# A change to a kernel

A Trainium2 kernel in Tile. Each change is traced through the code before it is run; then its result is given, and at the end why.

## The inputs

From the reference program:

~~~python
D_MODEL = 1024
BATCH = 1
SEQ = 256
DEPTH = 2
GRID_W = 64
CTX_LEN = 256
EPS = 1e-6
N_MOD = 6
A_HEADS = 4
A_HEAD_DIM = 128
A_CHUNK = 128
A_WIDTH = A_HEADS * A_HEAD_DIM
B_HEADS = 4
B_DK = 64
B_DV = 128
B_QK = B_HEADS * B_DK
B_V = B_HEADS * B_DV
B_GATE_RANK = 16
B_GATE_TEMP = 16.0
B_CHUNK = 64
B_COLS = 2 * B_QK + 2 * B_V + 2 * B_GATE_RANK
EVEN_IN = 2 * A_WIDTH + B_COLS
EVEN_OUT = A_WIDTH + B_V
C_HEADS = 16
C_NOPE = 64
C_ROPE = 32
C_VDIM = 64
C_Q_RANK = 256
C_KV_RANK = 256
ODD_SPLITS = (C_Q_RANK, C_KV_RANK, C_ROPE)
ODD_IN = C_Q_RANK + C_KV_RANK + C_ROPE
C_OUT = C_HEADS * C_VDIM
C_SCALE = (C_NOPE + C_ROPE) ** -0.5
Q_BLOCK = 128
ROPE_BASE = 10000.0
FF_HIDDEN = 2816
N_EXPERTS = 8
TOP_K = 2
MOE_HIDDEN = 3584
N_EVEN = (DEPTH + 1) // 2
N_ODD = DEPTH // 2
kernel_name = 'hybrid_dit_gmlp_gla_mla_moe'
~~~

The reference program's inputs, by name, type and shape:

~~~text
x: float32 [1, 256, 1024]
c: float32 [1, 1024]
ctx: float32 [1, 256, 1024]
c_ctx: float32 [1024]
mod_w: float32 [2, 1024, 6144]
mod_b: float32 [2, 6144]
norm_mix_g: float32 [2, 1024]
norm_ffn_g: float32 [2, 1024]
final_g: float32 [1024]
ev_w_in: float32 [1, 1024, 2592]
a_ln_g: float32 [1, 512]
a_ln_b: float32 [1, 512]
a_ws: float32 [1, 4, 128, 128]
a_bs: float32 [1, 4, 128]
b_gate_w: float32 [1, 2, 16, 256]
b_gate_b: float32 [1, 2, 256]
b_norm_g: float32 [1, 128]
ev_w_out: float32 [1, 1024, 1024]
od_w_in: float32 [1, 1024, 544]
c_q_norm_g: float32 [1, 256]
c_w_uq: float32 [1, 256, 1536]
c_kv_norm_g: float32 [1, 256]
c_w_ukv: float32 [1, 256, 2048]
od_w_out: float32 [1, 1024, 1024]
ff_w_gate: float32 [1, 1024, 2816]
ff_w_up: float32 [1, 1024, 2816]
ff_w_down: float32 [1, 2816, 1024]
moe_router: float32 [1, 1024, 8]
moe_w_gate: float32 [1, 8, 1024, 3584]
moe_w_up: float32 [1, 8, 1024, 3584]
moe_w_down: float32 [1, 8, 3584, 1024]
~~~

## The kernel

This version passes the check below. Parts that the changes do not touch are left out, as marked.

~~~python
import numpy as np
from contextlib import ExitStack
import concourse.bass as bass
import concourse.tile as tile
from concourse import mybir
from concourse.masks import make_identity
from concourse._compat import with_exitstack
F = mybir.dt.float32
R = mybir.dt.float32r
I32 = mybir.dt.int32
AF = mybir.ActivationFunctionType
OP = mybir.AluOpType
AX = mybir.AxisListType
P = 128
D = 1024
T = 512
NCTX = 256
KD = D // P
EPS = 1e-6
FF = 2816
E = 8
HID = 3584
HEADS = 16
SCALE = 96.0 ** -0.5
BIG = 1.0e4
C_MODB = 0
C_NMIX = 96
C_NFFN = 112
C_C = 128
C_CCTX = 136
C_FIN = 144
C_GATEB = 152
C_BNORM = 156
C_QN = 157
C_KVN = 159
NCOL = 161
STREAMS = ((0, slice(0, NCTX)), (1, slice(NCTX, T)))
LAT = ((1, slice(0, T - NCTX)),)
@with_exitstack
def hybrid_kernel(ctx: ExitStack, tc: tile.TileContext, A, out, dbg=None, stop=None):
    nc = tc.nc
    v, s, g, pe, sy = nc.vector, nc.scalar, nc.gpsimd, nc.tensor, nc.sync
    cp = ctx.enter_context(tc.tile_pool(name="cp", bufs=1))
    sp = ctx.enter_context(tc.tile_pool(name="sp", bufs=4))
    pools = {"c": cp, "h": ctx.enter_context(tc.tile_pool(name="h", bufs=8))}
    def phase(psum, **tags):
        if "stack" in pools:
            pools["stack"].close()
        st = pools["stack"] = ExitStack()
        for tag, n in psum.items():
            pools[tag] = st.enter_context(tc.tile_pool(name="p_" + tag, bufs=n, space=bass.MemoryType.PSUM))
        for tag, n in tags.items():
            pools[tag] = st.enter_context(tc.tile_pool(name="p_" + tag, bufs=n))
    ctx.callback(lambda: pools["stack"].close())
    def C(shape, name, dt=F):
        return pools["c"].tile(shape, dt, tag=name, name=name)
    def U(name, dt=F, tag="u", n=512):
        return pools[tag].tile([P, n], dt, tag=tag, name=name)
    def HL(name):
        return U(name + "_h", R, "hi", 2048), U(name + "_l", R, "lo", 2048)
    def PS(name, tag="ps"):
        return pools[tag].tile([P, 512], F, tag=tag, name=name)
    def f(t):
        return t.bitcast(F)
    def raw(src, name):
        t = U(name, F, "w", 2048)
        n = 1
        for d in src.shape[1:]:
            n *= d
        tv = t[:, :n]
        if len(src.shape) == 3:
            tv = tv.rearrange("p (k n) -> p k n", k=src.shape[1])
        sy.dma_start(tv, src)
        return t, n
    def piece(src, name):
        t, n = raw(src, name)
        hi, lo = HL(name)
        s.activation(hi[:, :n], t[:, :n], AF.Copy)
        v.tensor_sub(lo[:, :n], t[:, :n], f(hi[:, :n]))
        k = src.shape[1]
        return (hi[:, :n].rearrange("p (k n) -> p k n", k=k),
                lo[:, :n].rearrange("p (k n) -> p k n", k=k))
    def rows(src, k):
        return src.rearrange("(k p) n -> p k n", p=P)
    def split(hi, lo, src):
        s.activation(hi, src, AF.Copy)
        v.tensor_sub(lo, src, f(hi))
    def mm3(o, pairs, start=True, stop=True):
        n = len(pairs)
        for i, (lh, ll, rh, rl) in enumerate(pairs):
            pe.matmul(o, lh, rh, start=start and i == 0, stop=False)
            pe.matmul(o, lh, rl, start=False, stop=False)
            pe.matmul(o, ll, rh, start=False, stop=stop and i == n - 1)
    phase(dict(ps=3, pg=3, px=2), w=3, hi=2, lo=2, u=6, n=16, g=14, ya=4, kz=2, qz=4, sm=2, S=4, e=4)
    cols = C([P, NCOL], "cols")
    sy.dma_start(cols, A["cols"])
    ident = C([P, P], "ident")
# ... lines 98 to 108 left out
    def load_h():
        hs = []
        for k in range(KD):
            t = U(f"h{k}", tag="h")
            sy.dma_start(t, A["hT"][k * P:(k + 1) * P, :])
            hs.append(t)
        return hs
    mc = [C([P, 48, 2], f"mc{l}") for l in range(2)]
# ... lines 117 to 119 left out
        ps = PS(f"mod{l}{G}", "px")
# ... lines 121 to 129 left out
        pt = PS(f"mt{l}{G}", "px")
        for i in range(4):
            pe.transpose(pt[:, i * P:(i + 1) * P], ev[:, i * P:(i + 1) * P], ident)
        src = pt.rearrange("p (i j x) -> p j i x", i=4, j=4)
        b0 = C_MODB + 48 * l + 16 * G
        for st in range(2):
# ... lines 136 to 148 left out
    def step(n=1):
        for _ in range(n):
            while background:
                if next(background[0], "end") != "end":
                    break
                background.pop(0)
    def drain():
        while background:
            step()
    class Rstd:
        def __init__(self, W, n, name, tiles=KD, tag="u", ptag="px", each=False):
            self.W, self.n, self.name, self.tiles, self.tag, self.k, self.each = W, n, name, tiles, tag, 0, each
            self.ps = PS(name + "ss", ptag)
        def add(self, *ts):
            last = self.tiles - 1
            for t in ts:
                q = U(f"{self.name}sq{self.k}", tag=self.tag)
                s.activation(q[:, :self.W], t, AF.Square)
                if self.k == max(0, self.tiles - 3):
                    s.activation(sp.tile([P, 1], F, tag="junk", name=self.name + "junk"), q[:, 0:1], AF.Sqrt)
                if 0 < self.k < last and not self.each:
                    v.tensor_add(q[:, :self.W], q[:, :self.W], self.acc[:, :self.W])
                self.acc = q
                if self.each or self.k >= last - 1:
                    for x in range(self.W // P):
                        c = x + self.k * self.W // P * self.each
                        pe.matmul(self.ps[:, c:c + 1], q[:, x * P:(x + 1) * P], ones[:, 0:1],
                                  start=x == 0 and self.k == (0 if self.each else max(0, last - 1)),
                                  stop=self.k == last and x == self.W // P - 1)
                self.k += 1
        def done(self):
            r = sp.tile([P, 16], F, tag="rstd", name=self.name + "r")
            m = self.W // P * (self.tiles if self.each else 1)
            s.activation(r[:, :m], self.ps[:, :m], AF.Sqrt, bias=epsc, scale=1.0 / self.n)
            v.reciprocal(r[:, :m], r[:, :m])
            return r
    def rstd_cols(tiles, W, n, name, tag="u", each=False):
        acc = Rstd(W, n, name, len(tiles), tag, each=each)
        acc.add(*tiles)
        return acc.done()
    def spread(r, c0, W, name):
        ps = PS(name + "b", "px")
        for x in range(W // P):
            dg = sp.tile([P, P], F, tag="diag", name=f"{name}d{x}")
            v.tensor_scalar(dg, ident, r[:, c0 + x:c0 + x + 1], None, op0=OP.mult)
            pe.matmul(ps[:, x * P:(x + 1) * P], ones, dg, start=True, stop=True)
        return ps
    def rstd_of(tiles, W, n, name, tag="u"):
        return spread(rstd_cols(tiles, W, n, name, tag), 0, W, name)
    def norm_mod(hs, W, streams, a, mcl, sh, name, r):
        r = spread(r, 0, W, name)
        his, los, ts = [], [], []
        def low(k):
            for st, sl in streams:
                v.scalar_tensor_tensor(los[k][:, sl], ts[k][:, sl], mcl[:, sh + k, st:st + 1], f(his[k][:, sl]),
                                       op0=OP.add, op1=OP.subtract)
# ... lines 205 to 217 left out
        return his, los
    def residual(k, ps, mcl, gi, streams, hs):
        for st, sl in streams:
            v.scalar_tensor_tensor(hs[k][:, sl], ps[:, sl], mcl[:, gi + k, st:st + 1], hs[k][:, sl],
                                   op0=OP.mult, op1=OP.add)
    w_in = A["ev_w_in"][0]
    def w_in_piece(c0, n, name):
        return piece(rows(w_in[:, c0:c0 + n], KD), name)
    first = mod_steps(0, 0)
    for _ in range(4):
# ... lines 228 to 230 left out
    for _ in first:
# ... lines 232 to 236 left out
    def proj_T(c0, n, name, pre=None):
        for j in range(0, n, 256):
            m = min(256, n - j)
            wh, wl = pre or w_in_piece(c0 + j, m, f"{name}{j}")
            step(2)
            for cc in range(0, m, P):
                ps = PS(f"{name}ps{j + cc}")
                mm3(ps, [(wh[:, k, cc:cc + P], wl[:, k, cc:cc + P], nh[k], nl[k]) for k in range(KD)])
                yield (j + cc) // P, ps
    def proj_tok(c0, name):
        for j in range(2):
            wh, wl = w_in_piece(c0 + 256 * j, 256, f"{name}{j}")
            step(2)
            for tp in range(2):
                ps = PS(f"{name}ps{j}{tp}")
                for t in range(2):
                    tt = slice((2 * tp + t) * P, (2 * tp + t + 1) * P)
                    o = ps[:, 256 * t:256 * (t + 1)]
                    mm3(o, [(nh[k][:, tt], nl[k][:, tt], wh[:, k], wl[:, k]) for k in range(KD)])
                    yield 2 * tp + t, slice(256 * j, 256 * (j + 1)), o
# ... lines 257 to 285 left out
    for _, ps in proj_T(2464, 128, "gf", wgf):
        s.activation(gft, ps, AF.Copy)
    DP = [(d, p) for d in range(2) for p in range(2)]
    z4, a4 = U("z4", F, "kz", 2048), U("a4", F, "kz", 2048)
    for i, (d, p) in enumerate(DP):
        ps = PS(f"lg{d}{p}", "pg")
# ... lines 292 to 306 left out
    for p, ps in proj_T(1280, 256, "kx", wk):
        kt[p] = U(f"k{p}", tag="g")
        s.activation(kt[p], ps, AF.Copy)
    for p, ps in proj_T(1024, 256, "qx"):
# ... lines 311 to 313 left out
    for t, cc, ps in proj_tok(1536, "vx"):
# ... lines 315 to 318 left out
    for p in range(2):
        ki, S = {}, {}
        for d in range(2):
# ... lines 322 to 330 left out
            decay = sp.tile([P, 8], F, tag="decay", name=f"dec{d}{p}")
# ... lines 332 to 391 left out
    for hd, ps in proj_T(2048, 512, "rx"):
# ... lines 393 to 401 left out
    for t, nm in ((lng, "a_ln_g"), (lnb, "a_ln_b"), (bsb, "a_bs")):
        a = A[nm]
        sy.dma_start(t, bass.AP(tensor=a.tensor, offset=a.offset, ap=[[0, P], [1, 512]]))
# ... lines 405 to 409 left out
    for t, cc, ps in proj_tok(512, "zv"):
# ... lines 411 to 421 left out
    for hd, ps in proj_T(0, 512, "ux"):
# ... lines 423 to 434 left out
    yh, yl = [], []
# ... lines 436 to 439 left out
    if dbg:
        dbg("yh", [f(t) for t in yh])
    def out_proj(w, xh, xl, W, mcl, gi, streams, hs, name, after=None):
        for j in range(4):
            wh, wl = piece(rows(w[:, 256 * j:256 * (j + 1)], KD), f"{name}{j}")
            for cc in range(2):
                ps = PS(f"{name}p{j}{cc}")
                mm3(ps[:, :W], [(wh[:, k, P * cc:P * (cc + 1)], wl[:, k, P * cc:P * (cc + 1)],
                                 xh[k][:, :W], xl[k][:, :W]) for k in range(KD)])
                residual(2 * j + cc, ps, mcl, gi, streams, hs)
                if after:
                    after(2 * j + cc)
# ... lines 452 to 458 left out
    phase(dict(ps=6, px=2), n=16, u=20, pad=14, w=4, hi=3, lo=3)
    def ff_piece(i, which):
        return piece(rows(A["ff_w_" + which][0, :, 256 * i:256 * (i + 1)], KD), f"f{which}{i}")
    pre = [ff_piece(0, "gate"), ff_piece(0, "up")]
    nh, nl = norm_mod(h, T, STREAMS, affn[0], mc[0], 24, "m0", r)
    NF = FF // 256
    def ff_down(i, act):
        wh, wl = piece(A["ff_w_down"][0, 256 * i:256 * (i + 1), :].rearrange("(f p) d -> p f d", p=P), f"fd{i}")
        for k in range(KD):
            ps = PS(f"fdp{i}{k}")
            cc = slice(k * P, (k + 1) * P)
            mm3(ps, [(wh[:, j, cc], wl[:, j, cc], act[j][0], act[j][1]) for j in range(2)])
            residual(k, ps, mc[0], 40, STREAMS, h)
    prev = None
# ... lines 473 to 492 left out
        prev = (i, act)
# ... lines 494 to 501 left out
    phase(dict(ps=3, sc=2, pt=2, px=1), hi=2, lo=2, o=8, u=5, w=3, n=16, vv=9, kh=5, ph=7, pr=4, lr=9)
    hl = [t[:, NCTX:] for t in h]
    NQ = T - NCTX
    w_in1 = A["od_w_in"][0]
    def swap(dst, src):
        for a in range(2):
            g.tensor_copy(dst[..., :, a, :], src[..., :, 1 - a, :])
# ... lines 509 to 536 left out
        res = []
# ... lines 538 to 550 left out
    ps = PS("krp")
# ... lines 552 to 558 left out
    def two(ap):
        return ap[:, None, NCTX:].to_broadcast([ap.shape[0], 2, NQ])
# ... lines 561 to 573 left out
        res = []
# ... lines 575 to 590 left out
    def up_weights(half):
        t, n = raw(rows(A["c_w_ukv"][0, :, 1024 * half:1024 * (half + 1)], 2), f"wkv{half}")
        tv = t.rearrange("p (k h s c) -> p k s h c", k=2, h=8, s=2)
        eh, el = [x.rearrange("p (k s h c) -> p k s h c", k=2, s=2, h=8) for x in HL(f"wkv{half}")]
        for k in range(2):
            s.activation(eh[:, k], tv[:, k], AF.Copy)
            v.tensor_sub(el[:, k], tv[:, k], f(eh[:, k]))
        return eh, el
    def values(half, eh, el):
        vs = []
        for tt in range(4):
            ps = PS(f"vp{half}{tt}")
            sl = slice(tt * P, (tt + 1) * P)
            mm3(ps, [(ckv[k][0][:, sl], ckv[k][1][:, sl], eh[:, k, 1], el[:, k, 1]) for k in range(2)])
            vh, vl = U(f"vh{half}{tt}", R, "vv"), U(f"vl{half}{tt}", R, "vv")
            split(vh, vl, ps)
            vs.append((vh, vl))
        return vs
    def scores(half, pr, Q, eh, el):
        ps = PS(f"kp{half}{pr}")
        mm3(ps, [(eh[:, k, 0, 2 * pr:2 * pr + 2], el[:, k, 0, 2 * pr:2 * pr + 2], ckv[k][0], ckv[k][1])
                 for k in range(2)])
        res = []
        for j in range(2):
            kh, kl = U(f"kh{half}{pr}{j}", R, "kh"), U(f"kl{half}{pr}{j}", R, "kh")
            split(kh[0:64], kl[0:64], ps[64 * j:64 * j + 64])
            g.tensor_copy(kh[64:96], f(krH[64:96]))
            g.tensor_copy(kl[64:96], f(krL[64:96]))
            for qq in range(2):
                q0 = NQ * j + P * qq
                nm = f"{half}{pr}{j}{qq}"
                sc = PS("sc" + nm, "sc")
                mm3(sc, [(Q[0][0:96, q0:q0 + P], Q[1][0:96, q0:q0 + P], kh[0:96], kl[0:96])])
                mx = sp.tile([P, 1], F, tag="mx", name="mx" + nm)
                v.reduce_max(mx, sc, axis=AX.X)
                v.tensor_scalar(mx, mx, -SCALE, None, op0=OP.mult)
                e = U("pr" + nm, tag="pr")
                sm_ = sp.tile([P, 1], F, tag="sum", name="sum" + nm)
                s.activation(e, sc, AF.Exp, bias=mx, scale=SCALE, accum_out=sm_)
                dg = sp.tile([P, P], F, tag="diag", name="dg" + nm)
                v.reciprocal(sm_, sm_)
                v.tensor_scalar(dg, ident, sm_, None, op0=OP.mult)
                res.append((e, dg))
        return res
    def attend(half, pr, probs, vs, oh, ol):
        pts = []
        for j in range(2):
            for xp in range(2):
                nm = f"{half}{pr}{j}{xp}"
                ps = PS("pt" + nm, "pt")
                for x in range(2):
                    for qq in range(2):
                        e, dg = probs[2 * j + qq]
                        c = (2 * xp + x) * P
                        pe.matmul(ps[:, NQ * x + P * qq:NQ * x + P * (qq + 1)], e[:, c:c + P], dg,
                                  start=True, stop=True)
                ph, pl = U("ph" + nm, R, "ph"), U("pl" + nm, R, "ph")
                split(ph, pl, ps)
                for x in range(2):
                    xs = slice(NQ * x, NQ * (x + 1))
                    pts.append((ph[:, xs], pl[:, xs]))
        o = PS(f"o{half}{pr}")
        c = slice(P * pr, P * (pr + 1))
        for j in range(2):
            mm3(o[:, NQ * j:NQ * (j + 1)],
                [(vs[x][0][:, c], vs[x][1][:, c], pts[4 * j + x][0], pts[4 * j + x][1]) for x in range(4)])
        for j in range(2):
            hs = slice(64 * j, 64 * j + 64)
            split(oh[hs], ol[hs], o[hs, NQ * j:NQ * (j + 1)])
    oh, ol = [], []
    for i in range(4):
        a, b = U(f"oTh{i}", R, "o"), U(f"oTl{i}", R, "o")
        for c in range(2):
            oh.append(a[:, NQ * c:NQ * (c + 1)])
            ol.append(b[:, NQ * c:NQ * (c + 1)])
    prev = None
    qs = [queries(half) for half in range(2)]
    for half in range(2):
        eh, el = up_weights(half)
        vs = None
        for pr in range(4):
            probs = scores(half, pr, qs[half][pr], eh, el)
            if prev is not None:
                attend(*prev)
            if vs is None:
                vs = values(half, eh, el)
            prev = (half, pr, probs, vs, oh[4 * half + pr], ol[4 * half + pr])
    attend(*prev)
    rw, rwa = C([P, KD, E], "rw"), C([P, KD, E], "rwa")
    sy.dma_start(rw, A["moe_router"][0].rearrange("(k p) e -> p k e", p=P))
    rws = C([P, E, KD], "rws")
    v.tensor_tensor(rwa, rw, affn[1][:, :, 1:2].to_broadcast([P, KD, E]), op=OP.mult)
    v.tensor_tensor(rws.rearrange("p e k -> p k e"), rw, mc[1][:, 24:32, 1:2].to_broadcast([P, KD, E]), op=OP.mult)
    rwsum = C([P, E], "rwsum")
    v.reduce_sum(rwsum, rws, axis=AX.X)
    psl = PS("rlog", "sc")
    pe.matmul(psl[:, 2 * E:3 * E], ones, rwsum, start=True, stop=True)
    lg0 = C([P, E], "lg0")
    v.tensor_copy(lg0, psl[:, 2 * E:3 * E])
    m1 = Rstd(NQ, D, "m1", ptag="pt")
    def after(k):
        m1.add(hl[k])
    out_proj(A["od_w_out"][0], oh, ol, NQ, mc[1], 16, LAT, hl, "wo1", after)
    for k in range(KD):
        for tt in range(2):
            pe.matmul(psl[:, E * tt:E * (tt + 1)], hl[k][:, tt * P:(tt + 1) * P], rwa[:, k],
                      start=k == tt == 0, stop=k == KD - 1 and tt == 1)
    if dbg:
        dbg("h_mix1", h)
    if stop == "mix1":
        return
    r = m1.done()
    lg = C([P, 2, E], "lg")
    for tt in range(2):
        v.scalar_tensor_tensor(lg[:, tt], psl[:, E * tt:E * (tt + 1)], r[:, tt:tt + 1], lg0, op0=OP.mult, op1=OP.add)
    phase(dict(ps=4, py=2, px=2), x=9, a=7, mt=8, s=7, y=6, pad=1, c=1, hi=3, lo=3, w=6)
    wg, wu, wd = A["moe_w_gate"], A["moe_w_up"], A["moe_w_down"]
    NB = HID // 512
    XC = 32
    def up_piece(w, e, b, half, name):
        src = w[0, e, 512 * half:512 * (half + 1), 512 * b:512 * (b + 1)]
        if len(src.shape) == 3:
            return src.rearrange("a (k p) n -> p (a k) n", p=P)
        return src.rearrange("(k p) n -> p k n", p=P)
    def down_piece(e, r0):
        src = wd[0, e, r0:r0 + 256, :]
        if len(src.shape) == 3:
            return src.rearrange("a (k p) n -> p (a k) n", p=P)
        return src.rearrange("(k p) n -> p k n", p=P)
    def split_piece(t, n, k, name):
        hi, lo = HL(name)
        s.activation(hi[:, :n], t[:, :n], AF.Copy)
        v.tensor_sub(lo[:, :n], t[:, :n], f(hi[:, :n]))
        return [x[:, :n].rearrange("p (k n) -> p k n", k=k) for x in (t, hi, lo)]
    r = spread(r, 0, NQ, "m1")
    mf = []
    for k in range(KD):
        t = U(f"mf{k}", tag="x")
        v.scalar_tensor_tensor(t[:, :NQ], hl[k], affn[1][:, k, 1:2], r[:, :NQ], op0=OP.mult, op1=OP.mult)
        s.activation(t[:, :NQ], t[:, :NQ], AF.Identity, bias=mc[1][:, 24 + k, 1:2])
        mf.append(t)
    def iota_of(shape, name, pattern, base=0, mult=0):
        t = C(shape, name)
        g.iota(t, pattern=pattern, base=base, channel_multiplier=mult, allow_small_or_imprecise_dtypes=True)
        return t
    iota = iota_of([P, 2 * P], "iota", [[1, 2 * P]])
    iotax = iota_of([P, 4, XC], "iotax", [[0, 4], [1, XC]], base=P)
    ie = iota_of([P, E], "ie", [[1, E]])
    pref = iota_of([P, 2, E], "pref", [[0, 2], [-1, E]], base=8)
    tri = C([P, P], "tri")
    g.memset(tri, 1.0)
    g.affine_select(tri, tri, pattern=[[1, P]], compare_op=OP.is_gt, fill=0.0, base=0, channel_multiplier=-1)
    quarter = C([P, 4], "quarter")
    g.memset(quarter, 0.0)
    for q in range(4):
        g.memset(quarter[32 * q:32 * q + 32, q:q + 1], 1.0)
    mth, mtl = [[None] * 2 for _ in range(2)], [[None] * 2 for _ in range(2)]
    for tt in range(2):
        for half in range(2):
            pt = PS(f"mtp{tt}{half}", "px")
            for x in range(4):
                pe.transpose(pt[:, x * P:(x + 1) * P], mf[4 * half + x][:, tt * P:(tt + 1) * P], ident)
            a, b = U(f"mth{tt}{half}", R, "mt"), U(f"mtl{tt}{half}", R, "mt")
            split(a, b, pt)
            mth[half][tt], mtl[half][tt] = a, b
    def bc(x, shape):
        return x.to_broadcast(shape)
    oneh, top = [], []
    for r_ in range(2):
        mx = C([P, 2, 1], f"top{r_}")
        v.reduce_max(mx[:, :, 0], lg, axis=AX.X)
        eq = C([P, 2, E], f"oh{r_}")
        v.tensor_tensor(eq, lg, bc(mx, [P, 2, E]), op=OP.is_equal)
        v.tensor_mul(eq, eq, pref)
        one = C([P, 2, 1], f"first{r_}")
        v.reduce_max(one[:, :, 0], eq, axis=AX.X)
        v.tensor_tensor(eq, pref, bc(one, [P, 2, E]), op=OP.is_equal)
        if r_ == 0:
            v.scalar_tensor_tensor(lg, eq, -3.0e38, lg, op0=OP.mult, op1=OP.add)
        oneh.append(eq)
        top.append(mx)
    sel = C([P, 2, E], "sel")
    v.tensor_add(sel, oneh[0], oneh[1])
    pcnt = ps = PS("rank")
    pe.matmul(ps[:, 0:E], tri, sel[:, 0], start=True, stop=True)
    pe.matmul(ps[:, E:2 * E], tri, sel[:, 1], start=True, stop=False)
    pe.matmul(ps[:, E:2 * E], ones, sel[:, 0], start=False, stop=True)
    pe.matmul(ps[:, 2 * E:3 * E], ones, sel[:, 0], start=True, stop=False)
    pe.matmul(ps[:, 2 * E:3 * E], ones, sel[:, 1], start=False, stop=True)
    rg = C([P, 2, 2, E], "rg")
    rank, gates = rg[:, 0], rg[:, 1]
    v.tensor_scalar(rank, sel, -BIG, BIG, op0=OP.mult, op1=OP.add)
    v.tensor_add(rank, rank, ps[:, :2 * E].rearrange("p (t e) -> p t e", t=2))
    e2 = C([P, 2, 1], "e2")
    v.tensor_sub(e2, top[1], top[0])
    s.activation(e2, e2, AF.Exp)
    w1 = C([P, 2, 1], "w1")
    v.tensor_scalar(w1, e2, 1.0, None, op0=OP.add)
    v.reciprocal(w1, w1)
    v.tensor_mul(e2, e2, w1)
    v.tensor_tensor(gates, oneh[0], bc(w1, [P, 2, E]), op=OP.mult)
    gt2 = C([P, 2, E], "gt2")
    v.tensor_tensor(gt2, oneh[1], bc(e2, [P, 2, E]), op=OP.mult)
    v.tensor_add(gates, gates, gt2)
    def select(rk, gt, s0, name, more=False):
        def one(places, nm):
            st = U(nm + "s", R, "s")
            sl = [st[:, tt * P:(tt + 1) * P] for tt in range(2)]
            pt = PS(nm + "st", "px")
            for tt in range(2):
                v.tensor_scalar(sl[tt], places, rk[tt], None, op0=OP.is_equal)
                pe.transpose(pt[:, tt * P:(tt + 1) * P], f(sl[tt]), ident)
            for tt in range(2):
                pe.matmul(pt[:, NQ:NQ + 1], f(sl[tt]), gt[tt], start=(tt == 0), stop=(tt == 1))
            gs = sp.tile([P, 1], F, tag="gs", name=nm + "gs")
            v.tensor_copy(gs, pt[:, NQ:NQ + 1])
            return sl, pt, gs
        sl, pt, gs = one(iota[:, s0:s0 + P], name)
        slT = U(name + "sT", R, "s")
        v.tensor_copy(slT[:, :NQ], pt[:, :NQ])
        res = dict(sl=sl, slT=slT, gs=gs, name=name, more=more)
        if more:
            sx, pt, gsx = one(iotax.rearrange("p a b -> p (a b)"), name + "x")
            sxT = []
            for q in range(4):
                if q % 2 == 0:
                    t = U(f"{name}sxT{q}", R, "s")
                sxT.append(t[:, NQ * (q % 2):NQ * (q % 2 + 1)])
                v.tensor_scalar(sxT[q], pt[:, :NQ], quarter[:, q:q + 1], None, op0=OP.mult)
            res.update(sx=sx, sxT=sxT, gsx=gsx)
        return res
    def gather(ga):
        name, sl = ga["name"], ga["sl"]
        xh, xl = ga["x"] = [], []
        for half in range(2):
            for src, dst, nm in ((mth, xh, "xh"), (mtl, xl, "xl")):
                ps = PS(f"{name}{nm}p{half}", "px")
                for x in range(4):
                    for tt in range(2):
                        pe.matmul(ps[:, x * P:(x + 1) * P], src[half][tt][:, x * P:(x + 1) * P], sl[tt],
                                  start=(tt == 0), stop=(tt == 1))
                t = U(f"{name}{nm}{half}", R, "x")
                if nm == "xh":
                    s.activation(t, ps, AF.Copy)
                else:
                    v.tensor_copy(t, ps)
                dst.extend(t[:, x * P:(x + 1) * P] for x in range(4))
        if ga["more"]:
            ps = PS(name + "xx", "px")
            for k in range(KD):
                for i in range(4):
                    src = (mth, mtl)[i // 2][k // 4][i % 2]
                    pe.matmul(ps[:, XC * k:XC * (k + 1)], src[:, (k % 4) * P:(k % 4 + 1) * P],
                              ga["sx"][i % 2][:, :XC], start=(i == 0), stop=(i == 3))
            ga["xx"] = U(name + "xxs", tag="x")
            v.tensor_copy(ga["xx"][:, :XC * KD], ps[:, :XC * KD])
        return ga
    def quarters(o, lhs, w, first, last):
        for q in range(4):
            pe.matmul(o[32 * q:32 * q + 32], lhs, w[q], start=first, stop=last)
    def expert(e, ga, between={}):
        (xh, xl), name, more = ga["x"], ga["name"], ga["more"]
        py = [PS(f"{name}y{x}", "py") for x in range(2)]
        if more:
            xx, pyx = ga["xx"], PS(name + "yx")
        def down(b, ah, al, ax):
            for half in range(2):
                raw_, n = raw(down_piece(e, 512 * b + 256 * half), f"{name}d{b}{half}")
                wf, wh, wl = split_piece(raw_, n, 2, f"{name}d{b}{half}")
                for j in range(2):
                    c = 2 * half + j
                    cs = slice(c * P, (c + 1) * P)
                    first, last = b == 0 and c == 0, b == NB - 1 and c == 3
                    for x in range(2):
                        xs = slice(512 * x, 512 * (x + 1))
                        mm3(py[x], [(ah[:, cs], al[:, cs], wh[:, j, xs], wl[:, j, xs])], start=first, stop=last)
                    if more:
                        quarters(pyx[:, :NQ], ax[:, XC * c:XC * (c + 1)],
                                 [wf[:, j, 256 * q:256 * (q + 1)] for q in range(4)], first, last)
        prev = None
        for b in range(NB):
            if b in between:
                between[b]()
            pss = []
            if more:
                px = PS(f"{name}px{b}")
            for i, (w, nm) in enumerate(((wg, "g"), (wu, "u"))):
                ps = PS(f"{name}{nm}p{b}")
                for half in range(2):
                    raw_, n = raw(up_piece(w, e, b, half, nm), f"{name}{nm}{b}{half}")
                    wf, wh, wl = split_piece(raw_, n, 4, f"{name}{nm}{b}{half}")
                    mm3(ps, [(xh[4 * half + k], xl[4 * half + k], wh[:, k], wl[:, k]) for k in range(4)],
                        start=(half == 0), stop=(half == 1))
                    if more:
                        for k in range(4):
                            kk = 4 * half + k
                            quarters(px[:, P * i:P * (i + 1)], xx[:, XC * kk:XC * (kk + 1)],
                                     [wf[:, k, P * q:P * (q + 1)] for q in range(4)], kk == 0, kk == KD - 1)
                pss.append(ps)
            a = U(f"{name}a{b}", tag="a")
            s.activation(a, pss[0], AF.Silu)
            v.tensor_mul(a, a, pss[1])
            ax = None
            if more:
                a2 = U(f"{name}a2{b}", tag="a")
                s.activation(a2[:, :P], px[:, :P], AF.Silu)
                v.tensor_mul(a2[:, :P], a2[:, :P], px[:, P:2 * P])
            if prev is not None:
                down(*prev)
            pt = PS(f"{name}at{b}", "px")
            for x in range(4):
                pe.transpose(pt[:, x * P:(x + 1) * P], a[:, x * P:(x + 1) * P], ident)
            ah, al = U(f"{name}ah{b}", R, "a"), U(f"{name}al{b}", R, "a")
            split(ah, al, pt)
            if more:
                pt = PS(f"{name}xt{b}", "px")
                pe.transpose(pt[:, :P], a2[:, :P], ident)
                ax = U(f"{name}ax{b}", tag="a")
                v.tensor_copy(ax[:, :P], pt[:, :P])
            prev = (b, ah, al, ax)
        down(*prev)
        yh_, yl_ = [], []
        for x in range(2):
            y = U(f"{name}yf{x}", tag="a")
            v.tensor_scalar(y, py[x], ga["gs"], None, op0=OP.mult)
            a, b = U(f"{name}yh{x}", R, "y"), U(f"{name}yl{x}", R, "y")
            split(a, b, y)
            yh_.append(a)
            yl_.append(b)
        if more:
            y = U(f"{name}yfx", tag="a")
            v.tensor_scalar(y[:, :NQ], pyx[:, :NQ], ga["gsx"], None, op0=OP.mult)
            yxh, yxl = U(f"{name}yxh", R, "y"), U(f"{name}yxl", R, "y")
            split(yxh[:, :NQ], yxl[:, :NQ], y[:, :NQ])
        ga["y"] = yh_, yl_
        if more:
            ga["yx"] = yxh, yxl
    def scatter(ga):
        (yh_, yl_), slT, name, more = ga["y"], ga["slT"], ga["name"], ga["more"]
        if more:
            (yxh, yxl), sxT = ga["yx"], ga["sxT"]
        for k in range(KD):
            ps = PS(f"{name}sc{k}", "px")
            cs = slice((k % 4) * P, (k % 4 + 1) * P)
            ops = [(yh_[k // 4][:, cs], slT[:, :NQ]), (yl_[k // 4][:, cs], slT[:, :NQ])]
            if more:
                cx = slice((k % 2) * P, (k % 2 + 1) * P)
                ops += [(yxh[:, cx], sxT[k // 2]), (yxl[:, cx], sxT[k // 2])]
            for i, (l_, r_) in enumerate(ops):
                pe.matmul(ps[:, :NQ], l_, r_, start=(i == 0), stop=(i == len(ops) - 1))
            residual(k, ps, mc[1], 40, LAT, hl)
    def columns(i):
        src, c = (rg, 0) if i == 0 else (rgo, i - 1)
        return [[src[:, x, tt, c:c + 1] for tt in range(2)] for x in range(2)]
    gat = {0: gather(select(*columns(0), 0, "e0"))}
    NO = E - 1
    cnt, key = C([P, E], "cnt"), C([P, E], "key")
    v.tensor_copy(cnt, pcnt[:, 2 * E:3 * E])
    v.scalar_tensor_tensor(key, cnt, 8.0, ie, op0=OP.mult, op1=OP.subtract)
    v.memset(key[:, 0:1], -100.0)
    gtr, pos = C([P, E, E], "gtr"), C([P, E], "pos")
    v.tensor_tensor(gtr, bc(key[:, None, :], [P, E, E]), bc(key[:, :, None], [P, E, E]), op=OP.is_gt)
    v.reduce_sum(pos, gtr, axis=AX.X)
    oho = C([P, NO, E], "oho")
    v.tensor_tensor(oho, bc(pos[:, None, :], [P, NO, E]), bc(ie[:, :NO, None], [P, NO, E]), op=OP.is_equal)
    pick = C([P, NO, E], "pick")
    idx, cnts = C([P, NO], "idx"), C([P, NO], "cnts")
    for src, dst in ((ie, idx), (cnt, cnts)):
        v.tensor_tensor(pick, oho, bc(src[:, None, :], [P, NO, E]), op=OP.mult)
        v.reduce_sum(dst, pick, axis=AX.X)
    idxi = C([P, NO], "idxi", I32)
    v.tensor_copy(idxi, idx)
    rgo = C([P, 2, 2, NO], "rgo")
    for x in range(2):
        for tt in range(2):
            v.tensor_tensor(pick, oho, bc(rg[:, x, tt][:, None, :], [P, NO, E]), op=OP.mult)
            v.reduce_sum(rgo[:, x, tt], pick, axis=AX.X)
    lens, over = C([P, 4], "lens"), C([P, 5], "over")
    v.tensor_copy(lens[:, 0:1], cnt[:, 0:1])
    v.tensor_copy(lens[:, 2:4], cnts[:, 1:3])
    v.tensor_scalar(lens[:, 1:2], cnts[:, 0:1], -float(XC), None, op0=OP.add)
    v.tensor_scalar(over[:, 0:4], lens, float(P), None, op0=OP.is_gt)
    v.reduce_max(over[:, 4:5], over[:, 0:4], axis=AX.X)
    overi = C([P, 5], "overi", I32)
    v.tensor_copy(overi, over)
    for i in range(E):
        if i == 0:
            er = 0
        else:
            er = bass.ds(nc.values_load(idxi[0:1, i - 1:i], engines=(mybir.EngineType.SP,), min_val=1, max_val=E - 1,
                                        skip_runtime_bounds_check_because="it is a sum of one of 1 .. 7"), 1)
        between = {}
        if i:
            between[1] = lambda: scatter(gat[i - 1])
        if i < E - 1:
            def ahead():
                gat[i + 1] = select(*columns(i + 1), 0, f"e{i + 1}", more=(i == 0))
            between[2] = ahead
            between[5] = lambda: gather(gat[i + 1])
        expert(er, gat[i], between)
    scatter(gat[E - 1])
    some = nc.values_load(overi[0:1, 4:5], min_val=0, max_val=1)
    with tc.If(some == 1):
        cre = C([P, 2, 2, 4], "cre")
        cidx = C([P, 4], "cidx", I32)
        v.tensor_copy(cre[:, :, :, 1:4], rgo[:, :, :, 0:3])
        v.tensor_copy(cre[:, :, :, 0:1], rg[:, :, :, 0:1])
        v.tensor_scalar(cre[:, 0, :, 1:2], cre[:, 0, :, 1:2], -float(XC), None, op0=OP.add)
        v.memset(cidx, 0)
        v.tensor_copy(cidx[:, 1:4], idxi[:, 0:3])
        with tc.For_i(0, 4, 1) as i:
            cur = C([P, 2, 2, 1], "cur")
            for x in range(2):
                v.tensor_copy(cur[:, x], cre[:, x, :, bass.ds(i, 1)])
            er = nc.values_load(cidx[0:1, bass.ds(i, 1)], engines=(mybir.EngineType.SP,), min_val=0, max_val=E - 1,
                                skip_runtime_bounds_check_because="it is 0 or a sum of one of 1 .. 7")
            ga = gather(select([cur[:, 0, tt] for tt in range(2)], [cur[:, 1, tt] for tt in range(2)], P, "x"))
            expert(bass.ds(er, 1), ga)
            scatter(ga)
    r = rstd_of(hl, NQ, D, "fin", "x")
    for k in range(KD):
        t = U(f"out{k}", tag="a")
        v.scalar_tensor_tensor(t[:, :NQ], hl[k], cols[:, C_FIN + k:C_FIN + k + 1], r[:, :NQ],
                               op0=OP.mult, op1=OP.mult)
        sy.dma_start(out[k * P:(k + 1) * P, :], t[:, :NQ])
def _rope_table():
    pos = np.arange(T - NCTX)
    inv = (10000.0 ** (-np.arange(0, 16, 2, dtype=np.float32) / np.float32(16))).astype(np.float32)
    tab = np.zeros((64, T), np.float32)
    tab[:32] = 1.0
    for grp, p in enumerate((pos // 64, pos % 64)):
        ang = (p.astype(np.float32)[None, :] * inv[:, None]).astype(np.float32)
        r0 = 16 * grp
# ... lines 1024 to 1028 left out
_DIRECT = ["mod_w", "a_ln_g", "a_ln_b", "a_bs", "b_gate_w", "ev_w_in", "ev_w_out", "od_w_in", "c_w_uq",
           "c_w_ukv", "od_w_out", "ff_w_gate", "ff_w_up", "ff_w_down", "moe_router", "moe_w_gate",
           "moe_w_up", "moe_w_down"]
def _layout(inputs):
    a = {n: np.ascontiguousarray(inputs[n]) for n in _DIRECT}
    a["hT"] = np.ascontiguousarray(np.concatenate([np.asarray(inputs["ctx"])[0].T, np.asarray(inputs["x"])[0].T], axis=1))
    a["wsT"] = np.ascontiguousarray(np.swapaxes(np.asarray(inputs["a_ws"])[0], 1, 2))
    vecs = ["mod_b", "norm_mix_g", "norm_ffn_g", "c", "c_ctx", "final_g", "b_gate_b", "b_norm_g", "c_q_norm_g", "c_kv_norm_g"]
    a["cols"] = np.ascontiguousarray(np.concatenate([np.asarray(inputs[n]).reshape(-1, P) for n in vecs], axis=0).T)
    a["rope"] = _rope_table()
    return a
def kernel(**inputs):
    import concourse.bacc as _bacc
    import concourse.tile as _tile
    from concourse.bass_utils import run_bass_kernel_spmd as _run
    nc = _bacc.Bacc("TRN2", target_bir_lowering=False, num_devices=1)
    arrays, aps = {}, {}
    for name, a in _layout(inputs).items():
        arrays[f"in_{name}_dram"] = a
        aps[name] = nc.dram_tensor(f"in_{name}_dram", a.shape, mybir.dt.from_np(a.dtype), kind="ExternalInput").ap()
    out = nc.dram_tensor("out_0_dram", (D, T - NCTX), F, kind="ExternalOutput").ap()
    with _tile.TileContext(nc) as tc:
        hybrid_kernel(tc, aps, out)
    r = _run(nc, [arrays], core_ids=[0])
# ... lines 1053 to 1055 left out
~~~

## The check

Each version is built for the chip and then run in the instruction-level simulator with its race detector on. The run must end, and the outputs must be finite and agree with the reference within bounds. A version can fail by a data race, a semaphore race, a deadlock, NaN or inf, wrong values, a read of memory that it has not written, or a refusal by the build. The simulator fills memory that was never written with NaN and refuses most reads of bytes that still belong to an earlier tile. Tile gives a tile its slot at its first write; tiles of one tag take their slots in the order in which the code first writes them, while other ready work may be reordered; a deadlock over slots is found when the kernel is built.

## Change 1, to the kernel above

~~~diff
--- before.py
+++ after.py
@@ -688,13 +688,16 @@
     lg0 = C([P, E], "lg0")
     v.tensor_copy(lg0, psl[:, 2 * E:3 * E])
     m1 = Rstd(NQ, D, "m1", ptag="pt")
-    def after(k):
-        m1.add(hl[k])
-    out_proj(A["od_w_out"][0], oh, ol, NQ, mc[1], 16, LAT, hl, "wo1", after)
-    for k in range(KD):
+    def logits(k):
         for tt in range(2):
             pe.matmul(psl[:, E * tt:E * (tt + 1)], hl[k][:, tt * P:(tt + 1) * P], rwa[:, k],
                       start=k == tt == 0, stop=k == KD - 1 and tt == 1)
+    def after(k):
+        m1.add(hl[k])
+        if k:
+            logits(k - 1)
+    out_proj(A["od_w_out"][0], oh, ol, NQ, mc[1], 16, LAT, hl, "wo1", after)
+    logits(KD - 1)
     if dbg:
         dbg("h_mix1", h)
     if stop == "mix1":
@@ -703,10 +706,11 @@
     lg = C([P, 2, E], "lg")
     for tt in range(2):
         v.scalar_tensor_tensor(lg[:, tt], psl[:, E * tt:E * (tt + 1)], r[:, tt:tt + 1], lg0, op0=OP.mult, op1=OP.add)
-    phase(dict(ps=4, py=2, px=2), x=9, a=7, mt=8, s=7, y=6, pad=1, c=1, hi=3, lo=3, w=6)
+    phase(dict(py=2, px=1, pyx=1, pys=1, ps=3), x=9, a=7, mt=8, s=7, y=6, pad=1, c=1, hi=3, lo=3, w=6)
     wg, wu, wd = A["moe_w_gate"], A["moe_w_up"], A["moe_w_down"]
     NB = HID // 512
     XC = 32
+    SC = 64
     def up_piece(w, e, b, half, name):
         src = w[0, e, 512 * half:512 * (half + 1), 512 * b:512 * (b + 1)]
         if len(src.shape) == 3:
@@ -733,8 +737,9 @@
         t = C(shape, name)
         g.iota(t, pattern=pattern, base=base, channel_multiplier=mult, allow_small_or_imprecise_dtypes=True)
         return t
-    iota = iota_of([P, 2 * P], "iota", [[1, 2 * P]])
+    iota = iota_of([P, P], "iota", [[1, P]])
     iotax = iota_of([P, 4, XC], "iotax", [[0, 4], [1, XC]], base=P)
+    iotas = iota_of([P, 2, SC], "iotas", [[0, 2], [1, SC]])
     ie = iota_of([P, E], "ie", [[1, E]])
     pref = iota_of([P, 2, E], "pref", [[0, 2], [-1, E]], base=8)
     tri = C([P, P], "tri")
@@ -792,7 +797,7 @@
     gt2 = C([P, 2, E], "gt2")
     v.tensor_tensor(gt2, oneh[1], bc(e2, [P, 2, E]), op=OP.mult)
     v.tensor_add(gates, gates, gt2)
-    def select(rk, gt, s0, name, more=False):
+    def select(rk, gt, name, kind="full"):
         def one(places, nm):
             st = U(nm + "s", R, "s")
             sl = [st[:, tt * P:(tt + 1) * P] for tt in range(2)]
@@ -805,10 +810,12 @@
             gs = sp.tile([P, 1], F, tag="gs", name=nm + "gs")
             v.tensor_copy(gs, pt[:, NQ:NQ + 1])
             return sl, pt, gs
-        sl, pt, gs = one(iota[:, s0:s0 + P], name)
+        short = kind == "short"
+        sl, pt, gs = one(iotas.rearrange("p a b -> p (a b)") if short else iota, name)
         slT = U(name + "sT", R, "s")
         v.tensor_copy(slT[:, :NQ], pt[:, :NQ])
-        res = dict(sl=sl, slT=slT, gs=gs, name=name, more=more)
+        more = kind == "more"
+        res = dict(sl=sl, slT=slT, gs=gs, name=name, more=more, short=short)
         if more:
             sx, pt, gsx = one(iotax.rearrange("p a b -> p (a b)"), name + "x")
             sxT = []
@@ -821,6 +828,19 @@
         return res
     def gather(ga):
         name, sl = ga["name"], ga["sl"]
+        def plain(sel_, n):
+            ps = PS(name + "xp", "px")
+            for k in range(KD):
+                for i in range(4):
+                    src = (mth, mtl)[i // 2][k // 4][i % 2]
+                    pe.matmul(ps[:, n * k:n * (k + 1)], src[:, (k % 4) * P:(k % 4 + 1) * P],
+                              sel_[i % 2][:, :n], start=(i == 0), stop=(i == 3))
+            t = U(name + "xx", tag="x")
+            v.tensor_copy(t[:, :n * KD], ps[:, :n * KD])
+            return t
+        if ga["short"]:
+            ga["xx"] = plain(sl, SC)
+            return ga
         xh, xl = ga["x"] = [], []
         for half in range(2):
             for src, dst, nm in ((mth, xh, "xh"), (mtl, xl, "xl")):
@@ -836,23 +856,59 @@
                     v.tensor_copy(t, ps)
                 dst.extend(t[:, x * P:(x + 1) * P] for x in range(4))
         if ga["more"]:
-            ps = PS(name + "xx", "px")
-            for k in range(KD):
-                for i in range(4):
-                    src = (mth, mtl)[i // 2][k // 4][i % 2]
-                    pe.matmul(ps[:, XC * k:XC * (k + 1)], src[:, (k % 4) * P:(k % 4 + 1) * P],
-                              ga["sx"][i % 2][:, :XC], start=(i == 0), stop=(i == 3))
-            ga["xx"] = U(name + "xxs", tag="x")
-            v.tensor_copy(ga["xx"][:, :XC * KD], ps[:, :XC * KD])
+            ga["xx"] = plain(ga["sx"], XC)
         return ga
     def quarters(o, lhs, w, first, last):
         for q in range(4):
             pe.matmul(o[32 * q:32 * q + 32], lhs, w[q], start=first, stop=last)
-    def expert(e, ga, between={}):
+    def short_expert(e, ga):
+        xx, name = ga["xx"], ga["name"]
+        py = PS(name + "y", "pys")
+        def halves(o, lhs, w, n, first, last):
+            for q in range(2):
+                pe.matmul(o[SC * q:SC * (q + 1)], lhs, w[:, n * q:n * (q + 1)], start=first, stop=last)
+        def down(b, at):
+            for half in range(2):
+                t, n = raw(down_piece(e, 512 * b + 256 * half), f"{name}d{b}{half}")
+                wf = t.rearrange("p (k n) -> p k n", k=2)
+                for j in range(2):
+                    c = 2 * half + j
+                    halves(py, at[:, P * j + SC * half:P * j + SC * (half + 1)], wf[:, j], 512,
+                           b == 0 and c == 0, b == NB - 1 and c == 3)
+        prev = None
+        for b in range(NB):
+            ps = PS(f"{name}p{b}")
+            for i, (w, nm) in enumerate(((wg, "g"), (wu, "u"))):
+                for half in range(2):
+                    t, n = raw(up_piece(w, e, b, half, nm), f"{name}{nm}{b}{half}")
+                    wf = t.rearrange("p (k n) -> p k n", k=4)
+                    for k in range(4):
+                        kk = 4 * half + k
+                        halves(ps[:, 256 * i:256 * (i + 1)], xx[:, SC * kk:SC * (kk + 1)], wf[:, k], 256,
+                               kk == 0, kk == KD - 1)
+            a = U(f"{name}a{b}", tag="a")
+            s.activation(a[:, :256], ps[:, :256], AF.Silu)
+            v.tensor_mul(a[:, :256], a[:, :256], ps[:, 256:])
+            if prev is not None:
+                down(*prev)
+            pt = PS(f"{name}at{b}", "px")
+            for j in range(2):
+                pe.transpose(pt[:, j * P:(j + 1) * P], a[:, j * P:(j + 1) * P], ident)
+            at = U(f"{name}t{b}", tag="a")
+            v.tensor_copy(at[:, :256], pt[:, :256])
+            prev = (b, at)
+            yield
+        down(*prev)
+        y = U(f"{name}yf", tag="a")
+        v.tensor_scalar(y, py, ga["gs"], None, op0=OP.mult)
+        ga["y"] = U(f"{name}yh", R, "y"), U(f"{name}yl", R, "y")
+        split(*ga["y"], y)
+        yield
+    def expert(e, ga):
         (xh, xl), name, more = ga["x"], ga["name"], ga["more"]
         py = [PS(f"{name}y{x}", "py") for x in range(2)]
         if more:
-            xx, pyx = ga["xx"], PS(name + "yx")
+            xx, pyx = ga["xx"], PS(name + "yx", "pyx")
         def down(b, ah, al, ax):
             for half in range(2):
                 raw_, n = raw(down_piece(e, 512 * b + 256 * half), f"{name}d{b}{half}")
@@ -869,8 +925,6 @@
                                  [wf[:, j, 256 * q:256 * (q + 1)] for q in range(4)], first, last)
         prev = None
         for b in range(NB):
-            if b in between:
-                between[b]()
             pss = []
             if more:
                 px = PS(f"{name}px{b}")
@@ -908,6 +962,7 @@
                 ax = U(f"{name}ax{b}", tag="a")
                 v.tensor_copy(ax[:, :P], pt[:, :P])
             prev = (b, ah, al, ax)
+            yield
         down(*prev)
         yh_, yl_ = [], []
         for x in range(2):
@@ -925,14 +980,19 @@
         ga["y"] = yh_, yl_
         if more:
             ga["yx"] = yxh, yxl
+        yield
     def scatter(ga):
-        (yh_, yl_), slT, name, more = ga["y"], ga["slT"], ga["name"], ga["more"]
+        (yh_, yl_), slT, name, more, short = ga["y"], ga["slT"], ga["name"], ga["more"], ga["short"]
         if more:
             (yxh, yxl), sxT = ga["yx"], ga["sxT"]
         for k in range(KD):
             ps = PS(f"{name}sc{k}", "px")
             cs = slice((k % 4) * P, (k % 4 + 1) * P)
-            ops = [(yh_[k // 4][:, cs], slT[:, :NQ]), (yl_[k // 4][:, cs], slT[:, :NQ])]
+            if short:
+                hs = slice(SC * (k // 4), SC * (k // 4 + 1))
+                ops = [(yh_[hs, cs], slT[hs, :NQ]), (yl_[hs, cs], slT[hs, :NQ])]
+            else:
+                ops = [(yh_[k // 4][:, cs], slT[:, :NQ]), (yl_[k // 4][:, cs], slT[:, :NQ])]
             if more:
                 cx = slice((k % 2) * P, (k % 2 + 1) * P)
                 ops += [(yxh[:, cx], sxT[k // 2]), (yxl[:, cx], sxT[k // 2])]
@@ -942,7 +1002,10 @@
     def columns(i):
         src, c = (rg, 0) if i == 0 else (rgo, i - 1)
         return [[src[:, x, tt, c:c + 1] for tt in range(2)] for x in range(2)]
-    gat = {0: gather(select(*columns(0), 0, "e0"))}
+    PLAN = [[(0, "full")], [(1, "more"), (7, "short")], [(2, "full")], [(6, "short")], [(3, "full")],
+            [(4, "full")], [(5, "short")]]
+    PLACES = dict(full=P, more=P + XC, short=SC)
+    gat = {0: gather(select(*columns(0), "e0"))}
     NO = E - 1
     cnt, key = C([P, E], "cnt"), C([P, E], "key")
     v.tensor_copy(cnt, pcnt[:, 2 * E:3 * E])
@@ -965,48 +1028,58 @@
         for tt in range(2):
             v.tensor_tensor(pick, oho, bc(rg[:, x, tt][:, None, :], [P, NO, E]), op=OP.mult)
             v.reduce_sum(rgo[:, x, tt], pick, axis=AX.X)
-    lens, over = C([P, 4], "lens"), C([P, 5], "over")
-    v.tensor_copy(lens[:, 0:1], cnt[:, 0:1])
-    v.tensor_copy(lens[:, 2:4], cnts[:, 1:3])
-    v.tensor_scalar(lens[:, 1:2], cnts[:, 0:1], -float(XC), None, op0=OP.add)
-    v.tensor_scalar(over[:, 0:4], lens, float(P), None, op0=OP.is_gt)
-    v.reduce_max(over[:, 4:5], over[:, 0:4], axis=AX.X)
-    overi = C([P, 5], "overi", I32)
+    over = C([P, E + 1], "over")
+    v.tensor_copy(over[:, 0:1], cnt[:, 0:1])
+    v.tensor_copy(over[:, 1:E], cnts)
+    for i, kind in sum(PLAN, []):
+        v.tensor_scalar(over[:, i:i + 1], over[:, i:i + 1], float(PLACES[kind]), None, op0=OP.is_gt)
+    v.reduce_max(over[:, E:E + 1], over[:, 0:E], axis=AX.X)
+    overi = C([P, E + 1], "overi", I32)
     v.tensor_copy(overi, over)
-    for i in range(E):
+    def place(i):
         if i == 0:
-            er = 0
-        else:
-            er = bass.ds(nc.values_load(idxi[0:1, i - 1:i], engines=(mybir.EngineType.SP,), min_val=1, max_val=E - 1,
-                                        skip_runtime_bounds_check_because="it is a sum of one of 1 .. 7"), 1)
+            return 0
+        return bass.ds(nc.values_load(idxi[0:1, i - 1:i], engines=(mybir.EngineType.SP,), min_val=1, max_val=E - 1,
+                                      skip_runtime_bounds_check_because="it is a sum of one of 1 .. 7"), 1)
+    def run(steps, between={}):
+        for b in range(NB + 1):
+            for what in between.get(b, []):
+                what()
+            for st in steps:
+                next(st)
+    for n, now in enumerate(PLAN):
         between = {}
-        if i:
-            between[1] = lambda: scatter(gat[i - 1])
-        if i < E - 1:
-            def ahead():
-                gat[i + 1] = select(*columns(i + 1), 0, f"e{i + 1}", more=(i == 0))
-            between[2] = ahead
-            between[5] = lambda: gather(gat[i + 1])
-        expert(er, gat[i], between)
-    scatter(gat[E - 1])
-    some = nc.values_load(overi[0:1, 4:5], min_val=0, max_val=1)
+        if n:
+            between[1] = [lambda i=i: scatter(gat[i]) for i, _ in PLAN[n - 1]]
+        if n < len(PLAN) - 1:
+            def ahead(i, kind):
+                gat[i] = select(*columns(i), f"e{i}", kind)
+            between[2] = [lambda x=x: ahead(*x) for x in PLAN[n + 1]]
+            between[5] = [lambda i=i: gather(gat[i]) for i, _ in PLAN[n + 1]]
+        run([(short_expert if kind == "short" else expert)(place(i), gat[i]) for i, kind in now], between)
+    for i, _ in now:
+        scatter(gat[i])
+    some = nc.values_load(overi[0:1, E:E + 1], min_val=0, max_val=1)
     with tc.If(some == 1):
-        cre = C([P, 2, 2, 4], "cre")
-        cidx = C([P, 4], "cidx", I32)
-        v.tensor_copy(cre[:, :, :, 1:4], rgo[:, :, :, 0:3])
+        cre = C([P, 2, 2, E], "cre")
+        cidx = C([P, E], "cidx", I32)
+        v.tensor_copy(cre[:, :, :, 1:E], rgo)
         v.tensor_copy(cre[:, :, :, 0:1], rg[:, :, :, 0:1])
-        v.tensor_scalar(cre[:, 0, :, 1:2], cre[:, 0, :, 1:2], -float(XC), None, op0=OP.add)
+        for i, kind in sum(PLAN, []):
+            v.tensor_scalar(cre[:, 0, :, i:i + 1], cre[:, 0, :, i:i + 1], -float(PLACES[kind]), None, op0=OP.add)
         v.memset(cidx, 0)
-        v.tensor_copy(cidx[:, 1:4], idxi[:, 0:3])
-        with tc.For_i(0, 4, 1) as i:
-            cur = C([P, 2, 2, 1], "cur")
-            for x in range(2):
-                v.tensor_copy(cur[:, x], cre[:, x, :, bass.ds(i, 1)])
-            er = nc.values_load(cidx[0:1, bass.ds(i, 1)], engines=(mybir.EngineType.SP,), min_val=0, max_val=E - 1,
-                                skip_runtime_bounds_check_because="it is 0 or a sum of one of 1 .. 7")
-            ga = gather(select([cur[:, 0, tt] for tt in range(2)], [cur[:, 1, tt] for tt in range(2)], P, "x"))
-            expert(bass.ds(er, 1), ga)
-            scatter(ga)
+        v.tensor_copy(cidx[:, 1:E], idxi)
+        with tc.For_i(0, E, 1) as i:
+            longer = nc.values_load(overi[0:1, bass.ds(i, 1)], min_val=0, max_val=1)
+            with tc.If(longer == 1):
+                cur = C([P, 2, 2, 1], "cur")
+                for x in range(2):
+                    v.tensor_copy(cur[:, x], cre[:, x, :, bass.ds(i, 1)])
+                er = nc.values_load(cidx[0:1, bass.ds(i, 1)], engines=(mybir.EngineType.SP,), min_val=0, max_val=E - 1,
+                                    skip_runtime_bounds_check_because="it is 0 or a sum of one of 1 .. 7")
+                ga = gather(select([cur[:, 0, tt] for tt in range(2)], [cur[:, 1, tt] for tt in range(2)], "x"))
+                run([expert(bass.ds(er, 1), ga)])
+                scatter(ga)
     r = rstd_of(hl, NQ, D, "fin", "x")
     for k in range(KD):
         t = U(f"out{k}", tag="a")
~~~

### Trace

1. The hunks, in order.
 - The logits loop becomes `logits(k)`, called from `after`; it writes `psl` (tag sc) and reads `hl`, `rwa`.
 - The phase line becomes `dict(py=2, px=1, pyx=1, pys=1, ps=3)`: 8 PSUM banks. px drops from 2 to 1 and ps from 4 to 3. x=9, a=7, s=7, y=6 are unchanged.
 - `SC = 64`, a smaller `iota`, a new `iotas`.
 - `select` takes `kind`; it uses tags s and px.
 - `gather` gains `plain` (px, x); a short expert gets one x tile.
 - New `short_expert` (pys, ps, px, a, w, y).
 - `expert` becomes a generator, with `pyx` in its own tag.
 - `scatter` gains half-partition operands for short experts.
 - `PLAN`, `PLACES`, `over`, `place`, `run`: seven rounds, round 1 running e1 (more) with e7 (short).
 - The overflow loop covers all E entries, with an inner `If`.

2. Logits. `after(k)` runs for k = 0..7 (`2 * j + cc`), and `logits(k - 1)` follows the residual of chunk k-1; `logits(KD - 1)` comes last. The start flag is set only at k = tt = 0. The Trainium skill's PSUM page states that a first matmul clears the bits of the whole bank in the quadrants written, so the tt = 1 columns then overwrite at k = 0 and add later. `lg0` was copied out before. This closes.

3. Short expert, indices. `iotas` holds 0..63 twice, so place p and p+64 name the same token. Up: `halves(ps[:, 256*i:...], ..., 256, ...)` puts hidden columns 256q..256q+255 on partitions 64q..64q+63. The transpose of column block j gives at[p, 128j + 64q + slot] = feature 256q + 128j + p. Down for half reads `at[:, P*j + SC*half : ...]` against rows 512b + 256·half + 128j + p. These match. `py` partition 64q + slot holds model columns 512q.., and `scatter` takes `hs = SC*(k//4)`, columns (k%4)·128: matching again.

4. Short expert, operands. Is an output at partition 64 with M = 64 legal? The column tile starts at 0 or 64, which the tensor-engine page allows. The K = 64 operands of `scatter` both start at partition 64·(k//4), so the row tile agrees. Gate finishes all eight kk before up starts in the same bank, so the second start clears bits only, not data. `plain` writes 64·8 = 512 columns, one bank.

5. PSUM total: 2+1+1+1+3 = 8 banks. It fits. With px=1 every px tile must be fully read before the next one in code order is first written.

6. Tag s, counted by hand (7 slots). Who holds slots when round 0 calls `ahead` at b=2?
 - e0: `st` ("e0s") is read last by `gather` of e0, so it is free. `slT` ("e0sT") is read by `scatter(gat[0])`, which is in round 1 at b=1. One slot held.
 - e1, kind more: "e1s" (read by gather), "e1sT" (read by scatter), "e1xs" (`sx`, read by `plain` in gather), "e1sxT0" and "e1sxT2" (made when `q % 2 == 0`, read by scatter). Five slots.
 - e7, kind short: "e7s" and "e7sT". Two slots.
 Sum 1 + 5 + 2 = 8, against s=7. In the code before, the same moment held 1 + 5 = 6.

7. Does the eighth tile merely wait, or is there a cycle? The first writes are in order e1s, e1sT, e1xs, e1sxT0, e1sxT2, e7s, e7sT. With e0sT held, e7s takes the seventh slot. e7sT is first written by `v.tensor_copy(slT[:, :NQ], pt[:, :NQ])`, where `pt` is "e7st", the only px bank. So e7st cannot be released until e7sT has a slot.

8. Which s tile could be freed meanwhile?
 - e1s and e1xs: last read by gather of e1, in `between[5]` of round 0. Its first matmuls write px tiles ("e1xhp0"), later in px order than e7st. Blocked.
 - e7s: its last read is `sel_[i % 2][:, :n]` in e7's gather, which needs px too. Blocked.
 - e0sT, e1sT, e1sxT0, e1sxT2: read by scatters, whose `PS(f"{name}sc{k}", "px")` tiles come later still. Blocked.
 So e7sT waits for an s slot, every s slot waits for a later px tile, and px waits for e7sT. Reordering other work cannot break it: expert 0 itself stalls at its own px tile "e0at2", which follows e7st in code order.

9. Could the earlier e0s slot be counted wrongly? Gather of e0 runs before the plan loop, and nothing else reads `sl`: `scatter` unpacks only `slT`. It is free, so the count of 8 already excludes it. The cycle stands with the most favourable releases.

10. Tag x (9 slots), same check. Round 0 at b=5: e0 has 4, e1 gets 5, e7 gets 1: 10. Round 1 at b=5: e1 5, e7 1, e2 4: also 10. In round 0 the tenth tile could still wait for expert 0's up matmuls at b=6, which need only ps.

11. In round 1 it could wait too. "e2xl1" waits with px held, so "e1at5" waits, then "e1ah5" waits, and "e7a5" follows it in tag a; "e7p5" then keeps one of 3 ps slots, leaving two for g6, px6 and u6, and u6 has to run to free an x tile.

12. Remaining places. ps=3 in round 1: g, px, u, then the short tile, each read before the next set, so it is sufficient on its own. `pyx` is used by e1 only; `pys` by 7, 6, 5 in separate rounds. `run` makes NB + 1 = 8 `next` calls, and both generators yield 7 + 1 times, so no StopIteration. The overflow loop subtracts each `PLACES` amount, and `over[:, i]` is compared with the same amount. No fault appears there.

13. Weighing. The indices and operands hold. The s-tag cycle of steps 6 to 8 follows from the code order and slot counts alone, on any schedule, and a slot deadlock is found when the kernel is built, before any value exists. The forecast is a deadlock over slots.

Verdict before the run: it deadlocks (chance of passing: 4 in 100).

### Result

The version deadlocked.

~~~text
DeadlockException: Deadlock detected!
Tile e7sT_7378 (needed by I-7379, InstTensorCopy from kernel.py::816) is waiting for a slot of tag 's' of pool 'p_s' (bufs=7); all of that tag's slots are held by e0sT_7041, e1sT_7350, e1s_7340, e1sxT0_7362, e1sxT2_7365, e1xs_7352, e7s_7368.
Tile e0at2_7493 (needed by I-7494, InstMatmult from kernel.py::956) is waiting for a slot of tag 'px' of pool 'p_px' (bufs=1); all of that tag's slots are held by e7st_7369.
Tile e0u41_h_7682 (needed by I-7684, InstActivation from kernel.py::726) is waiting for a slot of tag 'hi' of pool 'p_hi' (bufs=3); all of that tag's slots are held by e0d20_h_7581, e0d21_h_7599, e0u40_h_7664.
Tile e0up4_7661 (needed by I-7668, InstMatmult from kernel.py::91) is waiting for a slot of tag 'ps' of pool 'p_ps' (bufs=3); all of that tag's slots are held by e0gp3_7502, e0gp4_7624, e0up3_7539.
Tile e0u51_7916 (needed by I-7917, InstDMACopy from kernel.py::73) is waiting for a slot of tag 'w' of pool 'p_w' (bufs=6); all of that tag's slots are held by e0d30_7701, e0d31_7719, e0g50_7861, e0g51_7879, e0u41_7680, e0u50_7898.
If the tiles on a line above must be live at the same time, raise bufs= for their tag or give some of them another tag.
  line 1123, in kernel: with _tile.TileContext(nc) as tc:
~~~

## Trying a fix

Steps 6 to 8 found it: "e7sT" is the eighth live tile of tag s (bufs=7), and "e7st" keeps the only px slot from "e0at2". Steps 10 and 11 found the x shortage, ten against nine. Both counts are raised; px stays one because PSUM is full.

~~~diff
--- before.py
+++ after.py
@@ -707,5 +707,5 @@
     for tt in range(2):
         v.scalar_tensor_tensor(lg[:, tt], psl[:, E * tt:E * (tt + 1)], r[:, tt:tt + 1], lg0, op0=OP.mult, op1=OP.add)
-    phase(dict(py=2, px=1, pyx=1, pys=1, ps=3), x=9, a=7, mt=8, s=7, y=6, pad=1, c=1, hi=3, lo=3, w=6)
+    phase(dict(py=2, px=1, pyx=1, pys=1, ps=3), x=10, a=7, mt=8, s=8, y=6, pad=1, c=1, hi=3, lo=3, w=6)
     wg, wu, wd = A["moe_w_gate"], A["moe_w_up"], A["moe_w_down"]
     NB = HID // 512
~~~

Eight s and ten x slots cover round 0 and round 1 without waiting. Tag y still wants eight slots against six after round 1, but "e7yh" can wait: "e2at0" and scatter of e1 need nothing from it and then free six. The patch adds 4 KiB per partition, which the counted tiles appear to leave room for. The unrun overflow loop or the SBUF total could still fail; a pass is likely. Chance of passing: 80 in 100.

The patched version passed the check.

The run confirms that eight s slots, ten x slots and the single px bank let the build order this version and the check pass; the patched version was not run on a chip. It cures the fault by supplying the missing slots. No part of the change is given up, only 4 KiB per partition. No run had `s=8` with `x=9`, so the runs do not show that the x raise was needed.

## Why change 1 failed

The deciding rule is the one stated under the check: a tile takes its slot at its first write, and the tiles of one tag do so in code order. A shortage is only a wait unless every freeing read comes behind the waiting tile. Before the change, one expert was prepared at a time, so at most six s tiles were live against `s=7`, and `px=2` left a second bank.

On a chip. The build stops while the instructions are being ordered, so no program exists and nothing reaches a chip.

The trace in hindsight. The forecast of a deadlock over slots was right, and steps 6 to 8 decided it; the message confirms them.

The x shortage of steps 10 and 11 was not shown by a run. The patched version removes that shortage, because `x=10` holds the ten tiles. Tag y was not counted in the trace: at the end of round 1, e1 writes six tiles and e7 two against `y=6`. The patched version keeps that count and passed; the `scatter` of e1 can free six of them first. No deciding step rested on left-out lines.

To carry over. When a change makes more tiles of a tag live at once, or lowers the buffers of a tag, count the live tiles of each tag where most are live. Where a tag is short, check for each slot whether the last use that frees it depends on the waiting tile, also through a tile of another tag: here the copy waiting for an s slot reads the only px bank, which every use that would free an s slot needs.
